# A change to a kernel

A Trainium2 kernel in raw Bass. Each change is traced through the code before it is run; then its result is given, and at the end why.

## The inputs

From the reference program:

~~~python
D_MODEL = 2048
BATCH = 1
SEQ = 512
DEPTH = 1
DEC_BATCH = 8
DEC_SEQ = 1
PAST_LEN = 2048
PAGE_SIZE = 128
MIX_DIM = D_MODEL
CONV_DIM = MIX_DIM // 4
CONV_W = 3
HG_DIM = MIX_DIM // 4
HG_HEADS = 4
HG_DK = HG_DIM // HG_HEADS
HG_CHUNK = 16
HEAD_DIM = 64
ATTN_DIM = MIX_DIM - CONV_DIM - HG_DIM
N_HEADS = ATTN_DIM // HEAD_DIM
N_KV_HEADS = N_HEADS // 4
Q_PER_KV = N_HEADS // N_KV_HEADS
KV_DIM = N_KV_HEADS * HEAD_DIM
WINDOW = 128
N_GROUPS = 4
EXPERTS_PER_GROUP = 4
N_EXPERTS = N_GROUPS * EXPERTS_PER_GROUP
TOP_K = 2
D_EXPERT = D_MODEL // 4
ALPHA = (2 * DEPTH) ** 0.25
BETA = (8 * DEPTH) ** -0.25
LN_EPS = 1e-5
RMS_EPS = 1e-6
SPLIT_SIZES = (CONV_DIM, CONV_DIM, CONV_DIM, HG_DIM, HG_DIM, HG_DIM, HG_DIM, ATTN_DIM, KV_DIM, KV_DIM)
IN_DIM = sum(SPLIT_SIZES)
kernel_name = "hymba_hybrid_conv_hgrn2_swa_hmoe_step"
F32 = jnp.float32
_drawn_inputs = setup_inputs
def setup_inputs(seed: int = 0) -> dict:
    key = jax.random.key(seed)
    ks = jax.random.split(key, 24)
    nrm = lambda k, shape, scale: jax.random.normal(k, shape, F32) * scale
    w_buf = min(WINDOW, PAST_LEN)
    return {
        "x_prompt": nrm(ks[0], (BATCH, SEQ, D_MODEL), 1.0),
        "x_sample": nrm(ks[1], (DEC_BATCH, DEC_SEQ, D_MODEL), 1.0),
        "state_conv": nrm(ks[2], (DEPTH, DEC_BATCH, CONV_W - 1, CONV_DIM), 1.0),
        "state_hgrn": nrm(ks[3], (DEPTH, DEC_BATCH, HG_HEADS, HG_DK, HG_DK), 0.5),
        "cache_k_win": nrm(ks[4], (DEPTH, DEC_BATCH, w_buf, N_KV_HEADS, HEAD_DIM), 1.0),
        "cache_v_win": nrm(ks[5], (DEPTH, DEC_BATCH, w_buf, N_KV_HEADS, HEAD_DIM), 1.0),
        "w_in": nrm(ks[6], (DEPTH, D_MODEL, IN_DIM), D_MODEL ** -0.5),
        "w_out": nrm(ks[7], (DEPTH, MIX_DIM, D_MODEL), BETA * MIX_DIM ** -0.5),
        "conv_w": nrm(ks[8], (DEPTH, CONV_W, CONV_DIM), CONV_W ** -0.5),
        "hg_lb_param": nrm(ks[9], (DEPTH, HG_DIM), 1.0),
        "hg_gain": 1.0 + nrm(ks[10], (DEPTH, HG_DK), 0.02),
        "attn_sinks": nrm(ks[11], (DEPTH, N_HEADS), 1.0),
        "ln1_g": 1.0 + nrm(ks[12], (DEPTH, D_MODEL), 0.02),
        "ln1_b": nrm(ks[13], (DEPTH, D_MODEL), 0.02),
        "w_group": nrm(ks[14], (DEPTH, D_MODEL, N_GROUPS), D_MODEL ** -0.5),
        "b_group": nrm(ks[15], (DEPTH, N_GROUPS), 0.01),
        "w_router": nrm(ks[16], (DEPTH, D_MODEL, N_EXPERTS), D_MODEL ** -0.5),
        "b_router": nrm(ks[17], (DEPTH, N_EXPERTS), 0.01),
        "w_gate": nrm(ks[18], (DEPTH, N_EXPERTS, D_MODEL, D_EXPERT), D_MODEL ** -0.5),
        "w_up": nrm(ks[19], (DEPTH, N_EXPERTS, D_MODEL, D_EXPERT), D_MODEL ** -0.5),
        "w_down": nrm(ks[20], (DEPTH, N_EXPERTS, D_EXPERT, D_MODEL), BETA * D_EXPERT ** -0.5),
        "ln2_g": 1.0 + nrm(ks[21], (DEPTH, D_MODEL), 0.02),
        "ln2_b": nrm(ks[22], (DEPTH, D_MODEL), 0.02),
    }
def setup_inputs(seed=0):
    import zlib
    import numpy as np
    out = dict(_drawn_inputs(seed))
    spreads = {}
    factors = {'hg_gain': 21.57,
     'b_group': 168.698,
     'b_router': 27.406,
     'ln2_g': 20.894,
     'ln2_b': 21.545,
     'attn_sinks': 9.04}
    for name, (base, spread) in spreads.items():
        noise = np.random.default_rng([zlib.crc32(name.encode()), seed]).standard_normal(out[name].shape)
        drawn = base * np.exp(spread * noise) if base else spread * noise
        out[name] = __import__('jax').numpy.asarray(drawn.astype(out[name].dtype))
    for name, factor in factors.items():
        out[name] = (out[name] * factor).astype(out[name].dtype)
    return out
~~~

## The kernel

This version passes the check below. Parts that the changes do not touch are left out, as marked.

~~~python
import math
from contextlib import ExitStack
import numpy as np
import concourse.bass as bass
from concourse import mybir
F32 = mybir.dt.float32
F32R = mybir.dt.float32r
F16 = mybir.dt.float16
I32 = mybir.dt.int32
ALU = mybir.AluOpType
ACT = mybir.ActivationFunctionType
AX = mybir.AxisListType
D = 2048
SEQ, DB = 512, 8
T = SEQ + DB
HALF = T // 2
NT, TT = 5, T // 5
KC = D // 128
NU = 40
# ... lines 20 to 33 left out
def feature_order():
    cc, ch, cb = 512, 1024, 0
    hq, hf, hi, hg = 1536, 2048, 2560, 3072
# ... lines 37 to 42 left out
    for h in range(4):
        out += [np.arange(b + 128 * h, b + 128 * h + 128) for b in (hq, hf, hi, hg)]
# ... lines 45 to 55 left out
NQ = 4 * NU
STEPS = [(l, qb) for l in range(2) for qb in range(4)]
def schedule():
    at = {q: [] for q in range(NQ + 40)}
    for t in range(2):
        b = (24, 56)[t]
        at[b].append(("att_setup", t))
        for i in range(8):
            at[b + 1 + 3 * i].append(("att_scores", 8 * t + i))
            at[b + 4 + 3 * i].append(("att_turn", 8 * t + i))
# ... lines 66 to 81 left out
def build(nc, a, o):
# ... lines 83 to 88 left out
    IDENT = sb("IDENT", [128, 128], F32, 0)
    ONES = sb("ONES", [128, 128], F32, 512)
    NDIST = sb("NDIST", [128, 256], F32, 1024)
    MASK = sb("MASK", [128, 8, 128], F16, 2048)
    NDS = sb("NDS", [64, 2, 128], F32, 4096)
    SM = sb("SM", [128, 512], F32, 5120)
    O_RING = 7168
    RAW = sb("RAW", [128, 2, 2048], F32, O_RING)
    HI = sb("HI", [128, 2, 2048], F32R, O_RING + 16384)
    LO = sb("LO", [128, 2, 2048], F32R, O_RING + 32768)
# ... lines 99 to 101 left out
    O_Y = O_XT + 66560
    Y = sb("Y", [128, KC, T], F32, O_Y)
    O_PR = O_Y + 33280
    PR = sb("PR", [128, 16, T], F32, O_PR)
    O_T = O_PR + 33280
# ... lines 107 to 109 left out
    KCA = sb("KCA", [128, DB, 128], F32, O_T + 10240)
    VCA = sb("VCA", [128, DB, 128], F32, O_T + 14336)
    SELF = sb("SELF", [DB, 2, 128], F32, O_T + 18432)
# ... lines 113 to 169 left out
    HIST = SM[:, 64:128].rearrange("p (j b r) -> p j b r", j=4, b=DB)
    MX = SM[:, 128:144].rearrange("p (k j) -> p k j", j=4)
    MXS = SM[:, 144:150]
    DEC = SM[:, 152:156]
    FS = [SM[:, 160:168], SM[:, 168:176]]
    ST = SM[:, 192:312].rearrange("p (i n s) -> p i n s", i=NT, n=4)
    MV = SM[:, 320:340].rearrange("p (i s) -> p i s", i=NT)
    with ExitStack() as ctx:
        def sem(name):
            return ctx.enter_context(nc.semaphore(name))
        s_const = sem("const_in")
        s_ones = sem("ones_set")
        s_x = [sem(f"x_in{g}") for g in range(8)]
        s_xh = sem("x_hi")
        s_xl = sem("x_lo")
# ... lines 185 to 190 stand in the diff
        s_grp = sem("group_done")
        s_act = sem("act_chain")
        s_dve = sem("dve_chain")
        s_vt_t = sem("v_turned")
        s_vt = sem("v_copied")
        s_sc = sem("scores_ready")
        s_mx = sem("max_ready")
        s_ex = sem("exp_ready")
        s_p = sem("probs_ready")
        s_tp = sem("probs_turned")
        s_pt = sem("probs_t_copied")
        s_pv = sem("pv_ready")
        s_yc = sem("pv_copied")
        s_kc = sem("cache_in")
        s_self = sem("self_rows_in")
        s_w_kv = sem("kv_states_out")
# ... lines 207 to 325 left out
        EBF = small("EBF", [TT, 32])
        EBI = small("EBI", [1, 32], I32)
        def used(eng, u):
            if u < NU:
                eng.wait_ge(s_acc, 2 * u + 2)
            else:
                eng.wait_ge(s_ob, 2 * (u - NU) + 2)
        block = ctx.enter_context(nc.Block())
        def acc(m):
            return BANK[:, m % 3, 0:HALF]
        MB = [BANK[:, 3 + k, :] for k in range(5)]
        def slot(u):
            return PR[:, u % 16, :]
        def passed(eng):
            eng.sem_inc(s_passed, 1)
        @block.sync
        def _(sp):
            def unit(u, w):
                if u >= 2:
# ... lines 345 to 356 stand in the diff
            vc = a["cache_v"].rearrange("b s n -> s b n")
# ... lines 358 to 378 stand in the diff
                    sp.wait_ge(h_o, h)
                sp.dma_start(S0[:, :, :], a["s0"][h]).then_inc(h_s0, 16)
            def hg3(h):
                sp.wait_ge(h_st, h + 1)
# ... lines 383 to 403 stand in the diff
            for k in range(2):
                unit(NU + k, a["w_out"][k])
            sp.wait_ge(s_grp, 10)
            sp.wait_ge(h_out, 128)
            sp.dma_start(o["cs"], CVO[:, :, :]).then_inc(c_out, 16)
            sp.wait_ge(c_out, 16)
            def residual(m):
                if m < NRT:
                    sp.wait_ge(s_yl, m + 1)
                else:
                    sp.wait_ge(s_log, (m - NRT) // 4 + 1)
                sp.dma_start(RT[:, m % NRT, :], a["xT"][:, T * m:T * m + T]).then_inc(s_r[m % NRT], 16)
            for m in range(4):
                residual(m)
            def bload(i, m0, w, j):
# ... lines 419 to 421 left out
                        sp.wait_ge(b_lo[(i - NRAW) % NHL], (i - NRAW) // NHL + 1)
                else:
                    sp.wait_ge(b_lo[(2 + i) % NHL], (2 + i) // NHL + 1 + 4 * (j - 1))
                    passed(sp)
                sp.dma_start(RAWB[:, s, :], w).then_inc(b_raw[s], 16)
            for n in range(KC):
                if n + 2 < KC:
                    unit(NU + n + 2, a["w_out"][n + 2])
                if n + 4 < KC:
                    residual(n + 4)
                if n == 0:
                    sp.wait_ge(s_yl, KC)
                    sp.dma_start(WR[:, :, :], a["wr"]).then_inc(s_wr, 16)
                    sp.dma_start(GB1[:, :, :], a["gb1"]).then_inc(s_wr, 16)
                    sp.dma_start(LG[:, :], a["ln1g"]).then_inc(s_lg, 16)
                    sp.dma_start(LB[:, :], a["ln1b"]).then_inc(s_lg, 16)
                    for t, s in ((TRI, "tri"), (IOS, "ios"), (THB, "thb"), (IO24, "io24"), (IO4, "io4"), (IO16, "io16"), (CUTS, "cuts"), (VAL, "val"), (LIM, "lim"), (RB, "rb")):
                        sp.dma_start(t[:], a[s]).then_inc(s_rc, 16)
            sp.wait_ge(s_lo, NU + 16)
            for i in range(NRAW):
                if i == 2:
                    sp.wait_ge(s_ob, 2 * KC)
                bload(i, None, (a["w_gate"], a["w_up"])[i % 2][0, :, 2048 * (i // 2):2048 * (i // 2) + 2048], 0)
            for i in range(NT):
                if i >= NT - NXD:
                    sp.wait_ge(s_x1d, i - NT + NXD + 1)
                else:
                    sp.wait_ge(s_x1, i + 1)
                sp.dma_start(x1_rows[i * TT:(i + 1) * TT, :], R[:, i, :]).then_inc(s_x1w, 16)
            sp.wait_ge(b_yw, 16)
            for i in range(NRAW, 8):
                bload(i, None, (a["w_gate"], a["w_up"])[i % 2][0, :, 2048 * (i // 2):2048 * (i // 2) + 2048], 0)
            sp.wait_ge(r_idx, 1)
            nb = sp.value_load(EBI[0:1, 31:32], min_val=8, max_val=MAXB - 1) + 1
            def gate_up(j, m0):
                e = sp.value_load(EBI[0:1, bass.ds(j, 1)], min_val=0, max_val=NE - 1)
                for i in range(8):
# ... lines 459 to 480 left out
            passed(sp)
            sp.wait_ge(b_xl, 4 * nb + 4)
            passed(sp)
            sp.wait_ge(b_yw, 16 * nb + 16)
            passed(sp)
            for i in range(NT):
                for c, dst in ((0, YA), (1, YB)):
                    sp.dma_start(dst[:, i, :], y_rows[c * T + i * TT:c * T + (i + 1) * TT, :]).then_inc(f_in[i], 16)
            for i in (0, 1, 2, 4, 3):
                if i in (2, 3):
                    sp.wait_ge(f_y, i - 1)
                else:
                    sp.wait_ge(f_yd, 3 if i == 4 else i + 1)
                n = TT if i < NT - 1 else TT - DB
# ... lines 495 to 501 stand in the diff
        def _(pool):
            def lo(u):
# ... lines 504 to 513 stand in the diff
            pool.memset(XG[:, :], 0.0).then_inc(s_ones, 1)
            pool.wait_ge(s_lg, 32)
            for i in range(NT - NXD):
                pool.wait_ge(s_nrm, i + 1)
                pool.tensor_tensor(R[:, i, :], R[:, i, :], LG[:, :], ALU.mult).then_inc(s_x1g, 1)
                pool.wait_ge(s_x1g, i + 1)
                pool.tensor_tensor(R[:, i, :], R[:, i, :], LB[:, :], ALU.add).then_inc(s_x1, 1)
            pool.wait_ge(s_ones, 2)
            last_token, last_row = pool.to_reg(T - 1), pool.to_reg(2 * T - 1)
            def gather(j, landed):
                pool.tensor_copy(TIXC[:, :], TIX[:, bass.ds(j, 1)]).then_inc(b_ix, 1)
                pool.wait_ge(b_ix, j + 1)
                passed(pool)
                pool.indirect_dma_start(
                    out=XG[:, :], out_offset=None, in_=x1_rows,
# ... lines 529 to 553 left out
            scatter(nb)
            pool.wait_ge(b_xg, 16 * nb)
            passed(pool)
            for i in range(2, NT):
                pool.wait_ge(f_in[i], 32)
                pool.tensor_tensor(YA[:, i, :], YA[:, i, :], YB[:, i, :], ALU.add).then_inc(f_ab, 1)
            pool.wait_ge(f_ln, 32)
            for i in (2, 3):
                pool.wait_ge(f_g, i + 1)
                pool.tensor_tensor(R[:, i, :], R[:, i, :], LB2[:, :], ALU.add).then_inc(f_y, 1)
        @block.scalar
        def _(act):
            chain = [0]
            def done(ins):
                chain[0] += 1
# ... lines 569 to 575 stand in the diff
            def copy_proj(m):
                u, hf = m // 2, m % 2
                act.wait_ge(s_acc, m + 1)
                if u >= 16 and hf == 0:
# ... lines 580 to 586 stand in the diff
                if u in HG0:
                    scale = DK ** -0.5
                act.activation(PR[:, u % 16, hf * HALF:(hf + 1) * HALF], acc(m), ACT.Copy, scale=scale).then_inc(s_pr, 1)
# ... lines 590 to 596 stand in the diff
            def att_scores(s):
                l, qb = STEPS[s % 8]
                k0 = 128 if qb == 0 else 0
                act.wait_ge(s_mx, s + 1)
                for j in range(4):
                    ins = act.activation(SC[:, j, k0:256], SC[:, j, k0:256], ACT.Exp, bias=MX[:, 1, j:j + 1],
                                         accum_out=MX[:, 3, j:j + 1])
                done(ins)
                act.activation(MX[:, 2, :], MX[:, 2, :], ACT.Exp).then_inc(s_ex, 1)
            def att_turn(s):
                l, qb = STEPS[s % 8]
                h0 = 1 if qb == 0 else 0
                act.wait_ge(s_tp, s + 1)
                if s >= 1:
                    act.wait_ge(s_pv, s)
                for k in range(h0, 2):
                    ins = act.activation(PT[:, k, :, :], MB[2 + k].rearrange("p (c n) -> p c n", c=4), ACT.Copy)
                ins.then_inc(s_pt, 1)
            def smp(s, t):
                if s == 0:
                    act.wait_ge(s_m[0], t + 1)
                    for k in range(2):
                        ins = act.activation(KTS[:, 4 * k:4 * k + 4, :], MB[2 + k].rearrange("p (c n) -> p c n", c=4), ACT.Copy)
                    ins.then_inc(s_m[1], 1)
                elif s == 1:
                    act.wait_ge(s_m[2], t + 1)
                    act.activation(SST[:, 0:32], MB[0][:, 0:32], ACT.Copy)
                    act.activation(SST[:, 32:64], MB[1][:, 0:32], ACT.Copy).then_inc(s_m[3], 1)
# ... lines 625 to 628 left out
                elif s == 3:
                    act.wait_ge(s_m[8], t + 1)
                    act.activation(PST[:, :], MB[3][:, 0:64], ACT.Copy).then_inc(s_m[9], 1)
# ... lines 632 to 655 left out
                act.activation(e[:, :, 0, :], runs(SF[:, :], n)[:, :, 0, :], ACT.Exp).then_inc(h_fac, 1)
            def hg_final(h):
                act.wait_ge(h_vt, h + 1)
                act.activation(VTK[:, :, :], MB[2].rearrange("p (c n) -> p c n", c=4), ACT.Copy).then_inc(h_vtc, 1)
                act.wait_ge(h_acc, 8 * h + 8)
                act.activation(EF[:, 0, 0:SEQ], PF[:, :], ACT.Exp)
                act.activation(EF[:, 1, 0:SEQ], SF[:, :], ACT.Exp).then_inc(h_fin, 1)
            def hg(s, h):
                if s == 1:
                    act.wait_ge(h_kt, h + 1)
                    act.activation(PF[:, :], MB[2], ACT.Copy).then_inc(h_ktc, 1)
                elif s == 3:
                    act.wait_ge(h_gc, h + 1)
                    act.activation(EF[:, 1, :], EF[:, 1, :], ACT.Exp, scale=-1.0).then_inc(h_ge, 1)
                elif s == 5:
# ... lines 671 to 678 stand in the diff
                if q % 2 == 0 and q >= 2:
                    copy_proj(q // 2 - 1)
                if q % 4 == 0 and q // 4 + 1 < NU:
                    hi(q // 4 + 1)
                for what, n in MIX[q]:
                    if what == "att_setup":
                        att_setup(n)
                    elif what == "att_scores":
                        att_scores(n)
                    elif what == "att_turn":
                        att_turn(n)
                    elif what.startswith("smp"):
                        smp(int(what[3:]), n)
                    elif what == "hg_prep":
                        hg_prep(n)
                    elif what == "hg_factor":
                        hg_factor(n)
                    elif what == "hg_final":
                        hg_final(n)
                    elif what in ("hg1", "hg3", "hg5"):
                        hg(int(what[2:]), n)
            hi(NU)
            copy_proj(2 * NU - 1)
            act.wait_ge(s_acc, 2 * NU)
            for c in range(KC):
                if c in (8, 12):
                    act.wait_ge(s_grp, 8 if c == 8 else 10)
                act.activation(XH[:, c, :], Y[:, c, :], ACT.Copy).then_inc(s_yh, 1)
            act.wait_ge(h_out, 128)
            def residual_copies(k):
                act.wait_ge(s_turn, 4 * k + 4)
                for i in range(NT):
                    act.activation(R[:, i, 512 * k:512 * k + 512], BANK[0:TT, 2 + i, :], ACT.Copy).then_inc(s_rcp, 1)
            for n in range(KC):
                if n + 1 < KC:
                    hi(NU + n + 1)
# ... lines 715 to 731 left out
            def bhi(i, m0, j):
# ... lines 733 to 740 left out
                act.activation(HIB[:, s, :], RAWB[:, r, :], ACT.Copy).then_inc(b_hi, 1)
# ... lines 742 to 748 left out
            def token_hi(g, j):
                act.wait_ge(b_tx, 4 * j + g + 1)
                act.activation(XGH[:, 4 * g:4 * g + 4, :], BANK[:, 2 + g % 2, :].rearrange("p (c n) -> p c n", c=4), ACT.Copy).then_inc(b_xh, 1)
            def h_hi(j):
                act.wait_ge(b_th, j + 1)
                act.activation(HTH[:, :, :], BANK[:, 6, :].rearrange("p (c n) -> p c n", c=4), ACT.Copy).then_inc(b_hh, 1)
            def out_copy(n, i, j):
                act.wait_ge(b_used, 12 * j - 3 + i)
                act.activation(YO[:, 512 * n:512 * n + 512], BANK[:, 4 + n % 2, :], ACT.Copy).then_inc(b_y, 1)
# ... lines 758 to 790 left out
            bhi(3, 0, nb)
            for n in range(1, 4):
                out_copy(n, n, nb)
            for i in range(NT):
                act.wait_ge(f_st, i + 1)
                done(act.activation(YA[:, i, :], R[:, i, :], ACT.Square, bias=MV[0:TT, i, 0:1], accum_out=MV[0:TT, i, 1:2]))
                act.activation(MV[0:TT, i, 2:3], MV[0:TT, i, 1:2], ACT.Sqrt, bias=EPS_LN[0:TT, :], scale=1.0 / D).then_inc(f_sd, 1)
                act.wait_ge(f_rs, i + 1)
                act.activation(R[:, i, :], R[:, i, :], ACT.Identity, scale=MV[0:TT, i, 2:3], bias=MV[0:TT, i, 3:4]).then_inc(f_nm, 1)
        @block.vector
        def _(dve):
            chain = [0]
            def done(ins):
                chain[0] += 1
                ins.then_inc(s_dve, 1)
                dve.wait_ge(s_dve, chain[0])
# ... lines 807 to 815 stand in the diff
            done(dve.tensor_tensor(LBT, LBT, OML, ALU.mult))
            done(dve.tensor_tensor(LB0, LBT, LBT, ALU.subtract))
            done(dve.tensor_scalar(OML, LB0, -1.0, 1.0, ALU.mult, ALU.add))
            def att_scores(s):
                t, (l, qb) = s // 8, STEPS[s % 8]
                k0 = 128 if qb == 0 else 0
                dve.wait_ge(s_sc, s + 1)
                if s >= 1:
                    dve.wait_ge(s_tp, s)
                for j in range(4):
                    h = 8 * t + 4 * l + j
                    src = MB[j // 2].rearrange("p (c n) -> p c n", c=2)[:, j % 2, k0:256]
                    ins = dve.scalar_tensor_tensor(SC[:, j, k0:256], NDIST[:, k0:256], SLOPE[h], src, ALU.mult, ALU.add)
                done(ins)
                done(dve.tensor_reduce(MX[:, 0, :], SC[:, :, k0:256], AX.X, ALU.max))
# ... lines 831 to 833 left out
                dve.tensor_tensor(MX[:, 2, :], sk, MX[:, 0, :], ALU.subtract).then_inc(s_mx, 1)
# ... lines 835 to 840 left out
            def att_pv(s):
# ... lines 842 to 844 left out
                dve.tensor_copy(Y[b:b + 64, 4 * t:4 * t + 4, 128 * qb:128 * qb + 128],
                                MB[4][b:b + 64, :].rearrange("p (c n) -> p c n", c=4)).then_inc(s_yc, 1)
            def smp(s, t):
                if s == 2:
                    dve.wait_ge(s_m[4], t + 1)
                    done(dve.tensor_tensor(SSR[:, :], MB[1][0:64, 0:128], NDS[:, t, :], ALU.add))
                    done(dve.tensor_reduce(MXS[0:64, 0:1], SSR[:, :], AX.X, ALU.max))
                    sk = SINKC[0:64, t:t + 1]
                    done(dve.tensor_tensor(MXS[0:64, 0:1], MXS[0:64, 0:1], sk, ALU.max))
                    dve.tensor_scalar(MXS[0:64, 1:2], MXS[0:64, 0:1], -1.0, None, ALU.mult)
                    dve.tensor_tensor(MXS[0:64, 2:3], sk, MXS[0:64, 0:1], ALU.subtract).then_inc(s_m[5], 1)
                    dve.wait_ge(s_m[6], t + 1)
                    done(dve.tensor_tensor(MXS[0:64, 3:4], MXS[0:64, 3:4], MXS[0:64, 2:3], ALU.add))
                    done(dve.reciprocal(MXS[0:64, 3:4], MXS[0:64, 3:4]))
                    dve.tensor_scalar(SSR[:, :], SSR[:, :], MXS[0:64, 3:4], None, ALU.mult).then_inc(s_m[7], 1)
                elif s == 4:
                    dve.wait_ge(s_m[10], t + 1)
                    dve.tensor_copy(Y[:, 4 * t:4 * t + 4, SEQ:T],
                                    MB[4][:, 0:32].rearrange("p (b g) -> p g b", b=DB)).then_inc(s_grp, 1)
            def hg_prep(h):
                q0 = HG0[h]
# ... lines 866 to 872 stand in the diff
                done(dve.reciprocal(f, f))
                done(dve.tensor_scalar(f, f, OML[:, h:h + 1], LB0[:, h:h + 1], ALU.mult, ALU.add))
                dve.tensor_copy(FS[h % 2], f[:, SEQ:T]).then_inc(h_f, 1)
            def hg_k(h):
                f = slot(HG0[h] + 1)
                if h:
                    dve.wait_ge(h_out, 32 * h)
                done(dve.memset(SF[:, :], 0.0))
                dve.wait_ge(h_g, h + 1)
                dve.tensor_scalar(f, f, -1.0, 1.0, ALU.mult, ALU.add).then_inc(h_k, 1)
            def runs(tile, n):
                return tile.rearrange("p (b s n) -> p b s n", s=2, n=n)
            def hg_factor(x):
                h, l = x // 8, x % 8
                q, k = slot(HG0[h]), slot(HG0[h] + 1)
# ... lines 888 to 902 left out
            def hg_level(x):
                h, l = x // 8, x % 8
                dve.wait_ge(h_lev, 8 * h + l + 1)
                if l == 0:
                    m = MASK[:, l:l + 1, :].to_broadcast([128, 4, 128])
                    dve.tensor_tensor(AT[:, :, :], MB[0].rearrange("p (c n) -> p c n", c=4), m, ALU.mult).then_inc(h_acc, 1)
                else:
                    n = 1 << (l - 1)
                    m = runs(MASK[:, l, :], n)[:, :, 1, :].unsqueeze(1).to_broadcast([128, 4, 64 // n, n])
# ... lines 912 to 915 left out
            def hg(s, h):
# ... lines 917 to 955 left out
                elif s == 5:
# ... lines 957 to 959 left out
                    dve.tensor_tensor(Y[:, 8 + h, :], TMP[:, :], g, ALU.mult).then_inc(s_grp, 1)
            def conv(j):
                cc, ch, cb = (slot(CV0[j] + k) for k in range(3))
                dve.wait_ge(s_pr, 2 * CV0[j] + 6)
                y = Y[:, 12 + j, :]
# ... lines 965 to 976 left out
            for q in range(NQ):
                for what, n in MIX[q]:
                    if what == "att_scores":
                        att_scores(n)
                    elif what == "att_pv":
                        att_pv(n)
                    elif what.startswith("smp"):
                        smp(int(what[3:]), n)
                    elif what == "hg_prep":
                        hg_prep(n)
                    elif what == "hg_k":
                        hg_k(n)
                    elif what == "hg_factor":
                        hg_factor(n)
                    elif what == "hg_level":
                        hg_level(n)
                    elif what in ("hg0", "hg1", "hg2", "hg3", "hg4", "hg5"):
                        hg(int(what[2:]), n)
                    elif what == "conv":
                        conv(n)
            for c in range(KC):
# ... lines 998 to 1000 left out
                dve.tensor_tensor(XL[:, c, :], Y[:, c, :], XH[:, c, :].bitcast(F32), ALU.subtract).then_inc(s_yl, 1)
# ... lines 1002 to 1035 left out
            done(tt(LO_G[:, :, :], LO_G[:, :, :], T20[:, :, :], ALU.subtract))
# ... lines 1037 to 1044 left out
            tt(G4[1][:, :, :], gl, bc(col(GM), TT, NT, 4), ALU.subtract).then_inc(r_e, 1)
# ... lines 1046 to 1052 left out
            done(ts(G4[2][:, :, :], G4[0][:, :, :], 0.5, -NEG, ALU.subtract, ALU.mult))
# ... lines 1054 to 1063 left out
            tt(DIF[:, :], V2[:, :], V1[:, :], ALU.subtract).then_inc(r_e, 1)
# ... lines 1065 to 1081 left out
            tt(ONE[:, :, :], GE[:, :, 0:MAXB + 1], GE[:, :, 1:MAXB + 2], ALU.subtract)
# ... lines 1083 to 1112 left out
            def blo(i, m0, j):
                s, r = (i % NHL, i % NRAW) if m0 is None else ((2 + i) % NHL, (2 + i) % NRAW)
                dve.wait_ge(b_hi, i + 1 if m0 is None else 12 * j + i - 3)
                dve.tensor_tensor(LOB[:, s, :], RAWB[:, r, :], HIB[:, s, :].bitcast(F32), ALU.subtract).then_inc(b_lo[s], 1)
# ... lines 1117 to 1121 left out
            def token_lo(g, j):
                dve.wait_ge(b_xh, 4 * j + g + 1)
                dve.tensor_tensor(XGL[:, 4 * g:4 * g + 4, :], BANK[:, 2 + g % 2, :].rearrange("p (c n) -> p c n", c=4),
                                  XGH[:, 4 * g:4 * g + 4, :].bitcast(F32), ALU.subtract).then_inc(b_xl, 1)
            def h_lo(j):
                dve.wait_ge(b_hh, j + 1)
                dve.tensor_tensor(HTL[:, :, :], BANK[:, 6, :].rearrange("p (c n) -> p c n", c=4), HTH[:, :, :].bitcast(F32),
                                  ALU.subtract).then_inc(b_hl, 1)
# ... lines 1130 to 1192 left out
            rstd(3)
            gained(2)
            gained(3)
            rstd(4)
            gained(4)
            shifted(4)
        @block.tensor
        def _(pe):
            def products(bank, hw, lw, hf, c, ready):
                cols = slice(hf * HALF, (hf + 1) * HALF)
                pe.matmul(bank, hw[:, c, :], XH[:, c, cols], start=(c == 0), stop=False)
                pe.matmul(bank, hw[:, c, :], XL[:, c, cols], start=False, stop=False)
                ins = pe.matmul(bank, lw[:, c, :], XH[:, c, cols], start=False, stop=(c == KC - 1))
                if c == KC - 1:
                    ins.then_inc(ready, 1)
# ... lines 1208 to 1216 stand in the diff
                    for hf in range(2):
                        products(acc(hf), hw, lw, hf, c, s_acc)
            def quarter(u, hf, kq):
                m = 2 * u + hf
                if hf == 0 and kq == 0:
                    pe.wait_ge(s_hi, u + 1)
                    pe.wait_ge(s_lo, u + 1)
                if kq == 0 and m >= 3:
                    pe.wait_ge(s_pr, m - 2)
                hw = HI[:, u % 2, :].rearrange("p (c n) -> p c n", c=KC)
                lw = LO[:, u % 2, :].rearrange("p (c n) -> p c n", c=KC)
                for c in range(8 * kq, 8 * kq + 8):
                    products(acc(m), hw, lw, hf, c, s_acc)
# ... lines 1230 to 1236 stand in the diff
                    ins = pe.transpose(MB[2][:, 128 * c:128 * c + 128], slot(u0 + 1)[:, 128 * c:128 * c + 128], IDENT[:, :])
                ins.then_inc(s_vt_t, 1)
                for k in range(2):
                    ins = pe.transpose(MB[3][0:DB, 128 * k:128 * k + 128], slot(u0 + k)[:, SEQ:T], IDENT[:, :])
                ins.then_inc(s_vt_t, 1)
            def att_scores(s):
                t, (l, qb) = s // 8, STEPS[s % 8]
                u0, b = ATT0[t], 64 * l
                k0 = 128 if qb == 0 else 0
                if s >= 1:
                    pe.wait_ge(s_mx, s)
                for j in range(4):
                    dst = MB[j // 2].rearrange("p (c n) -> p c n", c=2)[:, j % 2, k0:256]
                    ins = pe.matmul(dst, slot(u0 + 2 + j)[b:b + 64, 128 * qb:128 * qb + 128],
                                    slot(u0)[b:b + 64, 128 * qb - 128 + k0:128 * qb + 128], start=True, stop=True)
                ins.then_inc(s_sc, 1)
            def att_turn(s):
# ... lines 1254 to 1258 left out
                for k in range(1 if qb == 0 else 0, 2):
                    for j in range(4):
                        ins = pe.transpose(MB[2 + k][:, 128 * j:128 * j + 128], SC[:, j, 128 * k:128 * k + 128], IDENT[:, :])
                ins.then_inc(s_tp, 1)
            def att_pv(s):
# ... lines 1264 to 1268 left out
                ks = [1] if qb == 0 else [0, 1]
                for k in ks:
                    ins = pe.matmul(MB[4][b:b + 64, :], VT[:, qb - 1 + k, b:b + 64], PT[:, k, :, :],
                                    start=(k == ks[0]), stop=(k == 1))
                ins.then_inc(s_pv, 1)
            def smp(s, t):
                u0 = ATT0[t]
                if s == 0:
                    pe.wait_ge(s_kc, 32 * (t + 1))
                    pe.wait_ge(s_self, 32 * (t + 1))
                    pe.wait_ge(s_pt, 8 * t + 8)
                    for b in range(DB):
                        ins = pe.transpose(MB[2 + b // 4][:, 128 * (b % 4):128 * (b % 4) + 128], KCA[:, b, :], IDENT[:, :])
# ... lines 1282 to 1291 left out
                elif s == 2:
                    pe.wait_ge(s_m[3], t + 1)
                    pe.transpose(MB[1][0:64, 0:128], SST[:, :], IDENT[:, :]).then_inc(s_m[4], 1)
                elif s == 3:
                    pe.wait_ge(s_m[7], t + 1)
                    pe.transpose(MB[3][:, 0:64], SSR[:, :], IDENT[0:64, 0:64]).then_inc(s_m[8], 1)
                elif s == 4:
                    pe.wait_ge(s_m[9], t + 1)
                    pe.wait_ge(s_yc, 8 * t + 8)
                    for b in range(DB):
                        for l in range(2):
                            c = 32 * l + 4 * b
                            ins = pe.matmul(MB[4][64 * l:64 * l + 64, 4 * b:4 * b + 4], VCA[:, b, 64 * l:64 * l + 64],
                                            PST[:, c:c + 4], start=True, stop=True)
                    ins.then_inc(s_m[10], 1)
            def hg_level(x):
# ... lines 1308 to 1316 left out
                for c in range(4):
                    cols = slice(128 * c, 128 * c + 128)
                    if l == 0:
                        ins = pe.matmul(MB[0][:, cols], k[:, cols], q[:, cols], start=True, stop=True)
                    else:
                        n = 1 << (l - 1)
                        qq = QF[:, z, cols].rearrange("p (b s n) -> p b s n", s=2, n=n)[:, :, 1, :]
                        ins = pe.matmul(MB[l % 2][:, 64 * c:64 * c + 64], QF[:, z, cols], qq, start=True, stop=True)
                ins.then_inc(h_lev, 1)
                if l == 4:
                    v = slot(HG0[h] + 2)
                    for c in range(4):
                        ins = pe.transpose(MB[2][:, 128 * c:128 * c + 128], v[:, 128 * c:128 * c + 128], IDENT[:, :])
                    ins.then_inc(h_vt, 1)
            def spread(h, c):
# ... lines 1332 to 1334 left out
                for b in range(4):
                    t = SEQ + 4 * c + b
                    ins = pe.transpose(MB[4][:, 128 * b:128 * b + 128], v[:, t:t + 1].to_broadcast([128, 128]), IDENT[:, :])
                ins.then_inc(h_vb, 1)
            def hg(s, h):
# ... lines 1340 to 1342 left out
                elif s == 1:
                    pe.wait_ge(h_ks, h + 1)
                    pe.wait_ge(h_vtc, h + 1)
                    for c in range(4):
                        ins = pe.transpose(MB[2][:, 128 * c:128 * c + 128], EF[:, 1, 128 * c:128 * c + 128], IDENT[:, :])
# ... lines 1348 to 1354 left out
                elif s == 4:
# ... lines 1356 to 1358 left out
                    for c in range(4):
                        cols = slice(128 * c, 128 * c + 128)
                        pe.matmul(MB[0][:, cols], VTK[:, c, :], AT[:, c, :], start=True, stop=(c == 0))
                        if c:
                            pe.matmul(MB[0][:, cols], SF[:, 128 * c - 128:128 * c], QF[:, 0, cols], start=False, stop=True)
# ... lines 1364 to 1371 left out
            for q in range(NQ):
# ... lines 1373 to 1376 left out
                for what, n in MIX[q]:
                    if what == "att_setup":
                        att_setup(n)
                    elif what == "att_scores":
                        att_scores(n)
                    elif what == "att_turn":
                        att_turn(n)
                    elif what == "att_pv":
                        att_pv(n)
                    elif what.startswith("smp"):
                        smp(int(what[3:]), n)
                    elif what == "hg_level":
                        hg_level(n)
                    elif what in ("hg0", "hg1", "hg2", "hg4", "hg5"):
                        hg(int(what[2:]), n)
            def turn(n):
# ... lines 1393 to 1397 left out
                for i in range(NT):
                    ins = pe.transpose(BANK[0:TT, 2 + i, 128 * (n % 4):128 * (n % 4) + 128], RT[:, n % NRT, i * TT:(i + 1) * TT], IDENT[:, :])
                ins.then_inc(s_turn, 1)
            def router(k):
                if k == 0:
                    pe.wait_ge(s_gw, 1)
                    for j, w in ((400, GW), (420, WR)):
                        for c in range(KC):
                            pe.matmul(BANK[0:TT, 7, j:j + 20], ONES[:, 0:TT], w[:, c, :], start=(c == 0), stop=(c == KC - 1))
                for i in range(NT):
                    for c in range(4):
                        ins = pe.matmul(BANK[0:TT, 7, 100 * k + 20 * i:100 * k + 20 * i + 20], RT[:, (4 * k + c) % NRT, i * TT:(i + 1) * TT],
                                        GW[:, 4 * k + c, :], start=(c == 0), stop=(c == 3))
                ins.then_inc(s_log, 1)
            for n in range(KC):
                u = NU + n
                pe.wait_ge(s_hi, u + 1)
                pe.wait_ge(s_lo, u + 1)
                if n == 0:
                    pe.wait_ge(s_pr, 2 * NU)
                hw = HI[:, u % 2, :].rearrange("p (c n) -> p c n", c=KC)
                lw = LO[:, u % 2, :].rearrange("p (c n) -> p c n", c=KC)
                if n == 0:
                    for c in range(KC):
                        pe.wait_ge(s_yl, c + 1)
                        for hf in range(2):
                            products(BANK[:, hf, 0:HALF], hw, lw, hf, c, s_ob)
                    continue
                for hf in range(2):
                    pe.wait_ge(s_rt, 2 * n + hf - 1)
                    for c in range(KC):
                        products(BANK[:, hf, 0:HALF], hw, lw, hf, c, s_ob)
                    if hf == 0 and n >= 1:
                        turn(n - 1)
                        if n % 4 == 0:
# ... lines 1433 to 1452 left out
            def tokens(g, j):
# ... lines 1454 to 1457 left out
                for c in range(4):
                    ins = pe.transpose(BANK[:, 2 + g % 2, 128 * c:128 * c + 128], XG[:, 4 * g + c:D:KC], IDENT[:, :])
# ... lines 1460 to 1477 left out
            def turn_h(j):
# ... lines 1479 to 1481 left out
                for c in range(4):
                    ins = pe.transpose(BANK[:, 6, 128 * c:128 * c + 128], H[:, c:512:4], IDENT[:, :])
# ... lines 1484 to 1510 left out
def kernel(x_prompt, x_sample, state_conv, state_hgrn, cache_k_win, cache_v_win,
           w_in, w_out, conv_w, hg_lb_param, hg_gain, attn_sinks, ln1_g, ln1_b,
# ... lines 1513 to 1517 left out
    arrays = {
        "xT": x.reshape(T, KC, 128).transpose(2, 1, 0).reshape(128, KC * T),
        "w_in": A(w_in)[0][:, feature_order()].reshape(KC, 128, NU, 128).transpose(2, 1, 0, 3).reshape(NU, 128, 2048),
# ... lines 1521 to 1550 left out
    arrays |= {
        "ident": np.eye(128, dtype=f),
        "ndist": np.where((dist >= 0) & (dist < WIN), -dist, NEG).astype(f),
        "mask": np.stack(levels, axis=1).astype(np.float16),
        "nds": (-slope[:, :, None] * (127 - np.arange(128))[None, None, :].astype(f)).astype(f),
# ... lines 1556 to 1565 left out
    outs = {"yp": (SEQ, D), "ys": (DB, D), "cs": (128, 4, 18), "hp": (4, 128, 128), "hs": (4, 128, DB, 128),
            "kp": (2, 128, 128), "vp": (2, 128, 128), "ks": (2, 128, DB, 128), "vs": (2, 128, DB, 128)}
# ... lines 1568 to 1575 left out
    return (
# ... lines 1577 to 1583 left out
        r["ks"].transpose(2, 1, 0, 3).reshape(1, DB, WIN, 4, HD),
        r["vp"].transpose(1, 0, 2).reshape(1, 1, WIN, 4, HD),
        r["vs"].transpose(2, 1, 0, 3).reshape(1, DB, WIN, 4, HD),
    )
~~~

## The check

Each version is built for the chip and then run in the instruction-level simulator with its race detector on. The run must end, and the outputs must be finite and agree with the reference within bounds. A version can fail by a data race, a semaphore race, a deadlock, NaN or inf, wrong values, a read of memory that it has not written, or a refusal by the build. The simulator fills memory that was never written with NaN and refuses most reads of bytes that still belong to an earlier tile.

## Change 1, to the kernel above

~~~diff
--- before.py
+++ after.py
@@ -185,6 +185,8 @@
         s_raw = [sem(f"weights_in{s}") for s in range(2)]
         s_hi = sem("weights_hi")
         s_lo = sem("weights_lo")
+        s_w0 = [sem(f"first_weights_in{k}") for k in range(4)]
+        s_hi0 = sem("first_weights_hi")
         s_lo0 = sem("first_weights_lo")
         s_acc = sem("proj_ready")
         s_pr = sem("proj_copied")
@@ -345,12 +347,16 @@
                     sp.wait_ge(s_lo, u - 1)
                 sp.dma_start(RAW[:, u % 2, :], w).then_inc(s_raw[u % 2], 16)
             xr = a["xT"].rearrange("p (g n) -> p g n", g=8)
-            unit(0, a["w_in"][0])
-            for g in range(8):
-                sp.dma_start(Y[:, 2 * g:2 * g + 2, :], xr[:, g, :]).then_inc(s_x[g], 16)
+            for k in range(4):
+                sp.dma_start(RAW[:, 0, 512 * k:512 * k + 512], a["w_in"][0, :, 512 * k:512 * k + 512]).then_inc(s_w0[k], 16)
+                for g in (2 * k, 2 * k + 1):
+                    sp.dma_start(Y[:, 2 * g:2 * g + 2, :], xr[:, g, :]).then_inc(s_x[g], 16)
             unit(1, a["w_in"][1])
-            for t, s in ((IDENT, "ident"), (NDIST, "ndist"), (MASK, "mask"), (NDS, "nds")):
+            unit(2, a["w_in"][2])
+            for t, s in ((IDENT, "ident"), (NDIST, "ndist"), (MASK, "mask")):
                 sp.dma_start(t[:], a[s]).then_inc(s_const, 16)
+            sp.dma_start(NDS[:, :, 1:128], a["nds"][:, :, 0:127]).then_inc(s_const, 16)
+            sp.dma_start(NDS[:, :, 0:1], a["nds"][:, :, 127:128]).then_inc(s_const, 16)
             for t, s in ((SINK, "sink"), (SINKC[0:64, :], "sinkc"), (GAIN, "gain"), (LBP, "lbp"), (CW, "cw"), (SM[:, 64:128], "hist")):
                 sp.dma_start(t, a[s]).then_inc(s_const, 16)
             kc = a["cache_k"].rearrange("b s n -> s b n")
@@ -358,21 +364,23 @@
             def caches(t):
                 if t:
                     sp.wait_ge(s_grp, t)
-                    sp.wait_ge(s_w_kv, 64 * t)
+                    sp.wait_ge(s_w_kv, 128 * t)
                 for dst, src in ((KCA, kc), (VCA, vc)):
-                    sp.dma_start(dst[0:127, :, :], src[1:128, :, 128 * t:128 * t + 128]).then_inc(s_kc, 16)
+                    sp.dma_start(dst[:, :, :], src[:, :, 128 * t:128 * t + 128]).then_inc(s_kc, 16)
             def att_setup(t):
                 sp.wait_ge(s_vt, 2 * t + 2)
-                sp.dma_start(KCA[127:128, :, :], SELF[:, 0, :]).then_inc(s_self, 16)
-                sp.dma_start(VCA[127:128, :, :], SELF[:, 1, :]).then_inc(s_self, 16)
+                sp.wait_ge(s_kc, 32 * (t + 1))
+                sp.dma_start(KCA[0:1, :, :], SELF[:, 0, :]).then_inc(s_self, 16)
+                sp.dma_start(VCA[0:1, :, :], SELF[:, 1, :]).then_inc(s_self, 16)
                 k_slot = slot(ATT0[t])
                 sp.dma_start(o["kp"][t], k_slot[:, SEQ - WIN:SEQ]).then_inc(s_w_kv, 16)
                 sp.dma_start(o["vp"][t], VT[:, 3, :]).then_inc(s_w_kv, 16)
             def smp0(t):
-                sp.wait_ge(s_kc, 32 * (t + 1))
                 sp.wait_ge(s_self, 32 * (t + 1))
-                sp.dma_start(o["ks"][t], KCA[:, :, :]).then_inc(s_w_kv, 16)
-                sp.dma_start(o["vs"][t], VCA[:, :, :]).then_inc(s_w_kv, 16)
+                for out, src in ((o["ks"][t], KCA), (o["vs"][t], VCA)):
+                    sp.dma_start(out[0:112], src[1:113, :, :]).then_inc(s_w_kv, 16)
+                    sp.dma_start(out[112:127], src[113:128, :, :]).then_inc(s_w_kv, 16)
+                    sp.dma_start(out[127:128], src[0:1, :, :]).then_inc(s_w_kv, 16)
             def hg_states(h):
                 if h:
                     sp.wait_ge(h_out, 32 * h)
@@ -383,21 +391,24 @@
                 sp.dma_start(o["hp"][h], SF[:, 384:512]).then_inc(h_out, 16)
                 sp.wait_ge(h_sn, 2 * h + 2)
                 sp.dma_start(o["hs"][h], S0[:, :, :]).then_inc(h_out, 16)
-            caches(0)
             for q in range(NQ):
-                if q % 4 == 0 and q // 4 + 2 < NU:
+                if q % 4 == 0 and 3 <= q // 4 + 2 < NU:
                     unit(q // 4 + 2, a["w_in"][q // 4 + 2])
+                if q == 5:
+                    caches(0)
+                elif q == 62:
+                    caches(1)
                 for what, n in MIX[q]:
                     if what == "att_setup":
-                        if n == 1:
-                            caches(1)
-                        att_setup(n)
+                        pass
+                    elif what == "att_turn" and n % 8 == 1:
+                        att_setup(n // 8)
                     elif what == "smp0":
                         smp0(n)
                     elif what == "hg_k":
                         if n == 0:
                             sp.wait_ge(s_grp, 2)
-                            sp.wait_ge(s_w_kv, 128)
+                            sp.wait_ge(s_w_kv, 256)
                         hg_states(n)
                     elif what == "hg3":
                         hg3(n)
@@ -495,7 +506,7 @@
                 sp.dma_start(o["yp"][i * TT:i * TT + n, :], R[0:n, i, :]).then_inc(f_out, 16)
             sp.dma_start(o["ys"], R[TT - DB:TT, NT - 1, :]).then_inc(f_out, 16)
             sp.wait_ge(f_out, 16 * (NT + 1))
-            sp.wait_ge(s_w_kv, 128)
+            sp.wait_ge(s_w_kv, 256)
             sp.wait_ge(h_out, 128)
             sp.wait_ge(c_out, 16)
         @block.gpsimd
@@ -504,10 +515,6 @@
                 pool.wait_ge(s_hi, u + 1)
                 pool.tensor_tensor(LO[:, u % 2, :], RAW[:, u % 2, :], HI[:, u % 2, :].bitcast(F32), ALU.subtract).then_inc(s_lo, 1)
             pool.memset(ONES[:, :], 1.0).then_inc(s_ones, 1)
-            pool.wait_ge(s_hi, 1)
-            for k in range(4):
-                cols = slice(512 * k, 512 * k + 512)
-                pool.tensor_tensor(LO[:, 0, cols], RAW[:, 0, cols], HI[:, 0, cols].bitcast(F32), ALU.subtract).then_inc(s_lo if k == 3 else s_lo0, 1)
             for u in range(1, NU + 16):
                 lo(u)
             pool.wait_ge(s_ob, 2 * KC)
@@ -569,7 +576,7 @@
                 ins.then_inc(s_act, 1)
                 act.wait_ge(s_act, chain[0])
             def hi(u):
-                act.wait_ge(s_raw[u % 2], 16 * (u // 2 + 1))
+                act.wait_ge(s_raw[u % 2], 16 * (u // 2 + u % 2))
                 if u >= 2:
                     used(act, u - 2)
                 act.activation(HI[:, u % 2, :], RAW[:, u % 2, :], ACT.Copy).then_inc(s_hi, 1)
@@ -580,7 +587,7 @@
                     g = [0] * 6 + [1] * 6 + [2 + k // 4 for k in range(16)]
                     act.wait_ge(s_grp, g[u - 16] + 1)
                     if u - 16 in (0, 6):
-                        act.wait_ge(s_w_kv, 64 * (1 + (u - 16) // 6))
+                        act.wait_ge(s_w_kv, 128 * (1 + (u - 16) // 6))
                 scale = 1.0
                 if u in range(2, 6) or u in range(8, 12):
                     scale = HD ** -0.5
@@ -590,7 +597,7 @@
             def att_setup(t):
                 act.wait_ge(s_vt_t, 2 * t + 1)
                 if t:
-                    act.wait_ge(s_w_kv, 64 * t)
+                    act.wait_ge(s_w_kv, 128 * t)
                 act.activation(VT[:, :, :], MB[2].rearrange("p (c n) -> p c n", c=4), ACT.Copy).then_inc(s_vt, 1)
                 act.wait_ge(s_vt_t, 2 * t + 2)
                 act.activation(SELF[:, :, :], MB[3][0:DB, 0:256].rearrange("p (c n) -> p c n", c=2), ACT.Copy).then_inc(s_vt, 1)
@@ -671,8 +678,11 @@
                     act.wait_ge(h_ss, h + 1)
                     act.activation(QF[:, 1, 0:SEQ], MB[1], ACT.Sqrt, bias=EPS_RMS, scale=1.0 / DK)
                     act.activation(QF[:, 1, SEQ:T], MB[2][:, 0:DB], ACT.Sqrt, bias=EPS_RMS, scale=1.0 / DK).then_inc(h_rt, 1)
-            hi(0)
             for g in range(8):
+                if g % 2 == 0:
+                    cols = slice(256 * g, 256 * g + 512)
+                    act.wait_ge(s_w0[g // 2], 16)
+                    act.activation(HI[:, 0, cols], RAW[:, 0, cols], ACT.Copy).then_inc(s_hi if g == 6 else s_hi0, 1)
                 act.wait_ge(s_x[g], 16)
                 act.activation(XH[:, 2 * g:2 * g + 2, :], Y[:, 2 * g:2 * g + 2, :], ACT.Copy).then_inc(s_xh, 1)
             for q in range(NQ):
@@ -807,9 +817,13 @@
             dve.memset(EPS_LN, LN_EPS)
             dve.memset(EPS_RMS, RMS_EPS)
             for g in range(8):
+                if g % 2 == 0:
+                    cols = slice(256 * g, 256 * g + 512)
+                    dve.wait_ge(s_hi if g == 6 else s_hi0, 1 if g == 6 else g // 2 + 1)
+                    dve.tensor_tensor(LO[:, 0, cols], RAW[:, 0, cols], HI[:, 0, cols].bitcast(F32), ALU.subtract).then_inc(s_lo if g == 6 else s_lo0, 1)
                 dve.wait_ge(s_xh, g + 1)
                 dve.tensor_tensor(XL[:, 2 * g:2 * g + 2, :], Y[:, 2 * g:2 * g + 2, :], XH[:, 2 * g:2 * g + 2, :].bitcast(F32), ALU.subtract).then_inc(s_xl, 1)
-            dve.wait_ge(s_const, 160)
+            dve.wait_ge(s_const, 176)
             done(dve.tensor_tensor(LBT, LBP, LBP, ALU.subtract))
             done(dve.tensor_scalar(LBT, LBT, 1.0, None, ALU.add))
             done(dve.reciprocal(OML, LBT))
@@ -866,7 +880,7 @@
                 f = slot(q0 + 1)
                 dve.wait_ge(s_pr, 2 * q0 + 8)
                 if h == 0:
-                    dve.wait_ge(s_w_kv, 128)
+                    dve.wait_ge(s_w_kv, 256)
                 dve.tensor_scalar(f, f, -44.0, None, ALU.max).then_inc(h_clamp, 1)
                 dve.wait_ge(h_e, h + 1)
                 done(dve.tensor_scalar(f, f, 1.0, None, ALU.add))
@@ -1208,9 +1222,9 @@
             def first_unit():
                 hw = HI[:, 0, :].rearrange("p (c n) -> p c n", c=KC)
                 lw = LO[:, 0, :].rearrange("p (c n) -> p c n", c=KC)
-                pe.wait_ge(s_hi, 1)
                 for c in range(KC):
                     if c % 4 == 0:
+                        pe.wait_ge(s_hi0, c // 4 + 1) if c < 12 else pe.wait_ge(s_hi, 1)
                         pe.wait_ge(s_lo0, c // 4 + 1) if c < 12 else pe.wait_ge(s_lo, 1)
                     if c % 2 == 0:
                         pe.wait_ge(s_xl, c // 2 + 1)
@@ -1230,7 +1244,7 @@
             def att_setup(t):
                 u0 = ATT0[t]
                 pe.wait_ge(s_pr, 2 * u0 + 12)
-                pe.wait_ge(s_const, 160)
+                pe.wait_ge(s_const, 176)
                 if t:
                     pe.wait_ge(s_grp, t)
                 for c in range(4):
~~~

### Trace

1. Hunks, in diff order.
- Semaphores: `s_w0[0..3]` and `s_hi0` are new.
- SP start: unit 0 arrives as four 512-column DMAs on `s_w0[k]`, interleaved with the eight x DMAs. `unit(2)` moves ahead of the constants. NDS is loaded in two rotated pieces.
- Caches: all 128 rows are loaded, and the self row goes to partition 0. `smp0` writes each output in three DMAs, and `s_w_kv` thresholds double.
- SP loop: `unit` starts at 3, `caches(0)` is at q=5, `caches(1)` at q=62, and `att_setup` runs at `att_turn` 1 and 9.
- End of SP: `s_w_kv` goes from 128 to 256.
- Pool: the four unit-0 LO pieces and their `s_hi` wait are removed.
- ACT: `hi` threshold becomes `16 * (u // 2 + u % 2)`. Unit 0's HI is written in four pieces. The `s_w_kv` waits double.
- DVE: unit 0's LO is written in four pieces, the last incrementing `s_lo`. `s_const` becomes 176, and the `hg_prep` wait 256.
- PE: `first_unit` waits on `s_hi0`/`s_hi` per quarter. `s_const` becomes 176.

2. Constants count. DMAs on `s_const` were 4+6=10, giving 160. They are now 3+2+6=11, giving 176. Both printed waits use the full total, so completion order among the eleven does not matter. NDS columns 1..127 receive sources 0..126, and column 0 receives source 127. Every column is written once.

3. Does the rotation match the keys? Formerly KCA row p held cache row p+1 for p=0..126, and row 127 held self. Now row p holds cache row p for 1..127, with row 0 overwritten by self. Bias column p for cache row p is source p-1, as before. V is rotated the same way, and softmax with PV does not depend on key order. Outputs 0..111 come from rows 1..112, 112..126 from rows 113..127, and 127 from row 0. That is 112+15+1=128 rows, in the old order.

4. Can the self-row DMA land under the cache DMA? `att_setup` first has `sp.wait_ge(s_kc, 32 * (t + 1))`, the full count of two DMAs. `smp0` drops its `s_kc` wait but waits on `s_self`, whose DMAs were issued after that one on the same sequencer. Closed.

5. `s_w_kv`: `att_setup` issues 2 DMAs and `smp0` issues 6, so 8*16=128 per t and 256 in total. For t=1, `caches(1)` waits `s_grp>=1` and `s_w_kv>=128` before KCA is rewritten. ACT waits for 128 before VT and SELF are rewritten. The t=1 DMAs come after `caches(1)` on SP, so none of them can fill the first 128.

6. SP placement. By the schedule, `att_turn` 1 is at 24+4+3=31 and `att_turn` 9 at 56+7=63. `caches(0)` at 5 and `caches(1)` at 62 therefore precede them, if MIX keeps these positions; its construction is partly unprinted. ACT's copy of unit 16 (m=32) sits at q=66 and waits `s_w_kv>=128`, long after `smp0(0)`. No cycle appears here.

7. `s_raw` counts. Unit 0 no longer increments `s_raw[0]`. u=2 gives 16*(1+0)=16, the first increment; u=4 gives 32. u=1 gives 16, u=3 gives 32. For u=55 it is 16*(27+1)=448, the 28th odd unit. All agree.

8. Startup deadlock? SP's `unit(2)` waits `s_lo >= 1` before the constants. That needs HI pieces from ACT, which need `s_w0` and `s_x`, all issued earlier. DVE's startup loop waits for no constants. It moves.

9. HI pieces: g=0,2,4 give `s_hi0` 1,2,3 and g=6 gives `s_hi` 1. DVE waits `g // 2 + 1` = 1,2,3, then `s_hi>=1`. PE at c=0,4,8 waits `s_hi0` 1,2,3, and at c=12 `s_hi>=1`. Only ACT increments `s_hi`, in its program order. Columns for g=6 are 1536:2048. This closes for HI.

10. Who increments `s_lo`? Pool's program used to make every increment, so value 1 could only be unit 0's. Now DVE makes unit 0's increment with `.then_inc(s_lo if g == 6 else s_lo0, 1)`, and pool makes unit 1's in `lo(1)`. Does anything order `lo(1)` after DVE's last piece? `lo(u)` has one wait, `pool.wait_ge(s_hi, u + 1)`, so 2 for u=1. Before `lo(1)` pool has only the ONES memset.

11. `s_hi` reaches 2 at ACT's `hi(1)`. ACT gets there through `s_w0`, `s_x[6]`, `s_x[7]` and `s_raw[1] >= 16`; `used` applies only from u=2. At q=0 there is no `copy_proj`. `unit(1)` on SP is issued without waiting for LO. No edge from DVE appears in this chain. The removed pool block had placed LO of unit 0 before `lo(1)` on one strict-FIFO engine, and nothing replaces that.

12. Who can be misled? PE at c=12 has `pe.wait_ge(s_lo, 1)`, and SP in `unit(2)` has `sp.wait_ge(s_lo, u - 1)` with value 1. Suppose DVE is held just before its g=6 subtraction while ACT copies XH g=6,7 and does `hi(1)`, then pool finishes `lo(1)`. `s_lo` is 1 by unit 1's increment. SP may then overwrite RAW slot 0 with unit 2 while DVE reads it. PE's c=12 wait is met too early, though `s_xl>=7` right after it (c=12 waits `c // 2 + 1` = 7) follows DVE's g=6 LO piece in the DVE queue and shields PE. SP has no such second wait in its printed lines.

13. Is it likely in time? ACT's `hi(1)` covers 2048 elements and pool's subtraction several microseconds more, while DVE needs one 512-column piece. DVE normally wins, so values would probably be right. The order is nevertheless not established, and two engines' unordered increments can each meet `>= 1`. From value 2 upward, both are required and pool alone continues, so later waits are sound.

14. Operands: DVE's LO piece has two SBUF inputs at partition 0, so the quadrant rule in the Trainium skill's VectorE page is not touched. All accesses are fp32-sized and aligned.

15. Weighing: rotation, counts and cache ordering hold. The one fault is `s_lo` shared by DVE and pool with no order between the first two increments. The race detector is expected to report it as a wait on `s_lo >= 1` that either increment can satisfy, ahead of the resulting data race on RAW slot 0. A pass remains possible if the detector judges only the order actually simulated.

Verdict before the run: it fails with a semaphore race (chance of passing: 24 in 100).

### Result

The version was refused by the build.

~~~text
ValueError: Your last dimension for NDS_53 ap.ap=[[256, 64], [128, 2]] isn't contiguous! This results in O(n) DMAs for 1 element each. Fix or silence with `dma_start(..., allow_slow_non_contiguous=True)` or `with nc.allow_non_contiguous_dma(reason=...)`, which add [1, 1] padding
  line 1586, in kernel: build(nc, a, o)
  line 343, in build: @block.sync
  line 359, in _: sp.dma_start(NDS[:, :, 0:1], a["nds"][:, :, 127:128]).then_inc(s_const, 16)
~~~

## Trying a fix

The refused DMA is the change's `sp.dma_start(NDS[:, :, 0:1], a["nds"][:, :, 127:128])`. Its NDS side is `[[256, 64], [128, 2]]`: 64 partitions and two t values 128 elements apart, with no contiguous last run, so it takes one descriptor per element. Rotating only the last axis on the chip set this off. The repair must supply column 0 with distance 0 and column p with 128-p. The host table can hold that order as `(128 - p) % 128`. This also avoids the strided load's cost, where a permission flag would merely silence the check. The DMAs on `s_const` are then 3+1+6=10, or 160. Steps 10 to 12 also stand: `lo(1)` needs an order after DVE's first `s_lo` increment.

~~~diff
--- before.py
+++ after.py
@@ -354,8 +354,6 @@
             unit(1, a["w_in"][1])
             unit(2, a["w_in"][2])
-            for t, s in ((IDENT, "ident"), (NDIST, "ndist"), (MASK, "mask")):
+            for t, s in ((IDENT, "ident"), (NDIST, "ndist"), (MASK, "mask"), (NDS, "nds")):
                 sp.dma_start(t[:], a[s]).then_inc(s_const, 16)
-            sp.dma_start(NDS[:, :, 1:128], a["nds"][:, :, 0:127]).then_inc(s_const, 16)
-            sp.dma_start(NDS[:, :, 0:1], a["nds"][:, :, 127:128]).then_inc(s_const, 16)
             for t, s in ((SINK, "sink"), (SINKC[0:64, :], "sinkc"), (GAIN, "gain"), (LBP, "lbp"), (CW, "cw"), (SM[:, 64:128], "hist")):
                 sp.dma_start(t, a[s]).then_inc(s_const, 16)
@@ -516,4 +514,5 @@
                 pool.tensor_tensor(LO[:, u % 2, :], RAW[:, u % 2, :], HI[:, u % 2, :].bitcast(F32), ALU.subtract).then_inc(s_lo, 1)
             pool.memset(ONES[:, :], 1.0).then_inc(s_ones, 1)
+            pool.wait_ge(s_lo, 1)
             for u in range(1, NU + 16):
                 lo(u)
@@ -824,5 +823,5 @@
                 dve.wait_ge(s_xh, g + 1)
                 dve.tensor_tensor(XL[:, 2 * g:2 * g + 2, :], Y[:, 2 * g:2 * g + 2, :], XH[:, 2 * g:2 * g + 2, :].bitcast(F32), ALU.subtract).then_inc(s_xl, 1)
-            dve.wait_ge(s_const, 176)
+            dve.wait_ge(s_const, 160)
             done(dve.tensor_tensor(LBT, LBP, LBP, ALU.subtract))
             done(dve.tensor_scalar(LBT, LBT, 1.0, None, ALU.add))
@@ -1245,5 +1244,5 @@
                 u0 = ATT0[t]
                 pe.wait_ge(s_pr, 2 * u0 + 12)
-                pe.wait_ge(s_const, 176)
+                pe.wait_ge(s_const, 160)
                 if t:
                     pe.wait_ge(s_grp, t)
@@ -1567,5 +1566,5 @@
         "ndist": np.where((dist >= 0) & (dist < WIN), -dist, NEG).astype(f),
         "mask": np.stack(levels, axis=1).astype(np.float16),
-        "nds": (-slope[:, :, None] * (127 - np.arange(128))[None, None, :].astype(f)).astype(f),
+        "nds": (-slope[:, :, None] * ((128 - np.arange(128)) % 128)[None, None, :].astype(f)).astype(f),
         "tri": (np.arange(TT)[:, None] < np.arange(TT)[None, :]).astype(f),
         "ios": np.broadcast_to(np.arange(128, dtype=f) - CAP, (TT, 128)),
~~~

The whole NDS table now loads contiguously in rotated order, and both `s_const` waits equal its ten DMAs. Pool's wait puts every pool increment of `s_lo` after DVE's, so `s_lo >= 1` means unit 0. DVE's piece needs nothing from pool in the printed lines, so no cycle appears. The remaining risk is a fault behind the build refusal, in the moved cache loads or in left-out lines that depend on their old places. Chance of passing: 83 in 100.

The patched version passed the check.

The pass confirms that the contiguous load of the rotated host table is accepted and gives right values; it was not run on a chip. The patch cures the refusal and gives up the split load of `NDS`. No run tested `pool.wait_ge(s_lo, 1)` alone. It closes the order missing in steps 10 to 12, and gives up the overlap of Pool's `lo(1)` with DVE's last piece of unit 0.

## Why change 1 failed

The message gives the rule that decides the case: in raw Bass, the builder refuses a DMA whose last dimension is not contiguous, unless that is explicitly allowed. The Trainium skill's DMA page gives the background, that such a dimension lowers to one descriptor per element. Before the change the `NDS` table was loaded whole, so each partition's row was one run. The companion piece `NDS[:, :, 1:128]` also had contiguous runs.

On a chip. The build refuses this version, so no program exists and nothing reaches a chip.

The trace in hindsight. The statements of step 2 hold, but it missed the fault. It took up the `NDS` split, noted "Every column is written once", and checked coverage, the count and the completion order. It never formed the access pattern of the width-1 slice, which the declaration `[64, 2, 128]` made visible before the run. Step 14 then closed legality with "All accesses are fp32-sized and aligned", which says nothing of contiguity in a DMA.

Steps 10 to 12 trace a different fault: DVE's fourth piece and Pool's `lo(1)` both increment `s_lo`, and no printed edge orders them before `sp.wait_ge(s_lo, u - 1)` at u=2. An increment that a wait did not count is safe when it is ordered after the wait or after the increments that it counted, and Pool's was ordered after neither. That reasoning stands on the code, but the build stopped first, so no run showed the race. The patched version orders Pool's increment after DVE's.

Step 15 ranked this race first without asking whether the build would accept every new DMA. Its words "The one fault" are false: the one-column load is a second fault, and the one that stopped the version.

To carry over. When a change adds or splits a DMA, write out the [step, count] pattern of each piece on both sides. A width-1 slice of the last dimension can leave a strided dimension last, as it did here, and in raw Bass this builder refuses that unless it is explicitly allowed.
